# A change to a kernel

A Trainium2 kernel in raw Bass. Each change is traced through the code before it is run; then its result is given, and at the end why.

## The inputs

From the reference program:

~~~python
D_MODEL = 1024
BATCH = 1
SEQ = 512
DEPTH = 1
CHUNK = 64
N_HEADS = D_MODEL // 128
HEAD_DIM = 64
ATT_W = N_HEADS * HEAD_DIM
Q_BLOCK = 128
CONV_C = D_MODEL // 2
CONV_K = 31
PEER_HEADS = 8
PEER_DK = 128
PEER_DHALF = PEER_DK // 2
N_KEYS = 128
N_EXPERTS = N_KEYS * N_KEYS
PEER_TOPK = 16
PEER_BLOCK = 128
ALPHA = (2.0 * DEPTH) ** 0.25
BETA = (8.0 * DEPTH) ** -0.25
LN_EPS = 1e-5
SPLIT_SIZES = (ATT_W, ATT_W, ATT_W, N_HEADS, CONV_C, CONV_C, D_MODEL, D_MODEL)
IN_WIDTH = int(sum(SPLIT_SIZES))
kernel_name = "hybrid_fox_conformer_peer_block"
_drawn_inputs = setup_inputs
def setup_inputs(seed: int = 0) -> dict:
    key = jax.random.key(seed)
    ks = jax.random.split(key, 24)
    f32 = jnp.float32
    nrm = lambda k, shp: jax.random.normal(k, shp, f32)
    L, D = DEPTH, D_MODEL
    return {
        "x": nrm(ks[0], (BATCH, SEQ, D)),
        "c": nrm(ks[1], (BATCH, D)),
        "w_mod": nrm(ks[2], (L, D, 6 * D)) * (0.5 * D ** -0.5),
        "b_mod": nrm(ks[3], (L, 6 * D)) * 0.02,
        "w_in": nrm(ks[4], (L, D, IN_WIDTH)) * D ** -0.5,
        "b_f": jax.random.uniform(ks[5], (L, N_HEADS), f32, 1.0, 5.0),
        "conv_w": nrm(ks[6], (L, CONV_K, CONV_C)) * CONV_K ** -0.5,
        "conv_b": nrm(ks[7], (L, CONV_C)) * 0.02,
        "conv_ln_g": 1.0 + 0.02 * nrm(ks[8], (L, CONV_C)),
        "conv_ln_b": 0.02 * nrm(ks[9], (L, CONV_C)),
        "w_attn_out": nrm(ks[10], (L, ATT_W, D)) * (ATT_W ** -0.5 * BETA),
        "w_conv_out": nrm(ks[11], (L, CONV_C, D)) * (CONV_C ** -0.5 * BETA),
        "w_out": nrm(ks[12], (L, D, D)) * (D ** -0.5 * BETA),
        "ln1_g": 1.0 + 0.02 * nrm(ks[13], (L, D)),
        "ln1_b": 0.02 * nrm(ks[14], (L, D)),
        "peer_wq": nrm(ks[15], (L, D, PEER_HEADS * PEER_DK)) * D ** -0.5,
        "peer_sub_keys": nrm(ks[16], (L, 2, N_KEYS, PEER_DHALF)) * PEER_DHALF ** -0.5,
        "peer_u": nrm(ks[17], (L, N_EXPERTS, D)) * D ** -0.5,
        "peer_v": nrm(ks[18], (L, N_EXPERTS, D)) * BETA,
        "ln2_g": 1.0 + 0.02 * nrm(ks[19], (L, D)),
        "ln2_b": 0.02 * nrm(ks[20], (L, D)),
    }
def setup_inputs(seed=0):
    import zlib
    import numpy as np
    out = dict(_drawn_inputs(seed))
    spreads = {}
    factors = {'conv_b': 3.061, 'conv_ln_g': 3.967, 'conv_ln_b': 4.261, 'ln2_g': 2.835, 'ln2_b': 2.949}
    for name, (base, spread) in spreads.items():
        noise = np.random.default_rng([zlib.crc32(name.encode()), seed]).standard_normal(out[name].shape)
        drawn = base * np.exp(spread * noise) if base else spread * noise
        out[name] = __import__('jax').numpy.asarray(drawn.astype(out[name].dtype))
    for name, factor in factors.items():
        out[name] = (out[name] * factor).astype(out[name].dtype)
    return out
~~~

## The kernel

This version passes the check below. Parts that the changes do not touch are left out, as marked.

~~~python
from contextlib import ExitStack
import concourse.bass as bass
from concourse import mybir
F32 = mybir.dt.float32
F32R = mybir.dt.float32r
I32 = mybir.dt.int32
U32 = mybir.dt.uint32
ALU = mybir.AluOpType
ACT = mybir.ActivationFunctionType
AX = mybir.AxisListType.X
P = 128
D = 1024
T = 512
KD = D // P
TT = T // P
HEADS = 8
DH = 64
AW = HEADS * DH
AT = AW // P
CC = 512
CT = CC // P
TAPS = 31
PH = 8
NK = 128
TOPK = 16
HK = PH * TOPK
MODT = 6 * D // P
# ... lines 28 to 30 left out
HALF = D // 2
Q0, K0, F0, V0, C0, G0 = 0, 4, 8, 9, 13, 21
Y0, O0, W0, NBLK = 37, 45, 53, 61
RAW = 4
SPL = 3
STREAM = [("mod", m) for m in range(16)]
# ... lines 37 to 40 left out
AT_STREAM = {e: s for s, e in enumerate(STREAM)}
RECTS = [(0, 1, 16), (1, 1, 8), (2, 2, 5), (4, 4, 3), (8, 8, 1)]
NCAND = sum(na * nb for _, na, nb in RECTS)
CH = NK
GR = 8
LEAD = 16
# ... lines 47 to 52 stand in the diff
        KB = 1024
        base = (nc.sbuf_base + 31) // 32 * 32
        def sb(name, shape, dt, kb):
            return nc.alloc_sbuf_tensor_at(name, shape, dt, offset=base + int(kb * KB))
        def sem(name):
            return ctx.enter_context(nc.semaphore(name))
        bank = [ctx.enter_context(nc.psum_tensor(f"bank{i}", [P, 512], F32)) for i in range(8)]
# ... lines 60 to 79 left out
        gb = sb("gb", [P, KD, T], F32, 165)
        xn = sb("xn", [P, TT, D], F32, 149)
        uraw = sb("uraw", [P, KD, T], F32, 165)
        attT = sb("attT", [P, AT, T], F32, 181)
        frow = sb("frow", [HEADS, 4, T], F32, 189)
        cs = sb("cs", [P, D], F32, 197)
# ... lines 86 to 94 stand in the diff
        vraw = sb("vraw", [P, VR, HALF], F32, 168)
        vhi = sb("vhi", [P, VR, HALF], F32R, 176)
# ... lines 97 to 107 stand in the diff
        xfin = sb("xfin", [P, TT, D], F32, 72)
        rows2 = sb("rows2", [P, 3, D], F32, 88)
        cur = [201 * KB]
        def small(name, shape, dt):
            n = 4
            for s in shape[1:]:
                n *= s
            t = nc.alloc_sbuf_tensor_at(name, shape, dt, offset=base + cur[0])
            cur[0] += (n + 31) // 32 * 32
            return t
        ident = small("ident", [P, P], F32)
        iota = small("iota", [P, NK], F32)
        consts = small("consts", [P, P], F32)
        modc = small("modc", [P, MODT], F32)
        bmod = small("bmod", [P, MODT], F32)
        convw = small("convw", [P, CT, TAPS], F32)
        convv = small("convv", [P, 3, CT], F32)
        bf = small("bf", [HEADS, 1], F32)
        stats = small("stats", [P, TT, 2, 6], F32)
# ... lines 127 to 157 stand in the diff
        c_in = sem("c_in")
        raw_in = [sem(f"raw_in{i}") for i in range(RAW)]
        raw_free = sem("raw_free")
        blk_hi = sem("blk_hi")
        blk_lo = sem("blk_lo")
        blk_mm = sem("blk_mm")
        dch = sem("dch")
        ach = sem("ach")
        pch = sem("pch")
        const_r = sem("const_r")
# ... lines 168 to 217 left out
        sc_mm = sem("sc_mm")
        sc_read = sem("sc_read")
        gate_sub = sem("gate_sub")
        gate_exp = sem("gate_exp")
# ... lines 222 to 233 stand in the diff
        u_mm = sem("u_mm")
        gel_r = sem("gel_r")
        w_mul = sem("w_mul")
# ... lines 237 to 248 left out
        alone = sem("alone")
        class Chain:
            def __init__(self, eng, s):
                self.eng, self.s, self.n, self.turn = eng, s, 0, 0
            def link(self, ins):
                self.n += 1
                ins.then_inc(self.s, 1)
                self.eng.wait_ge(self.s, self.turn + self.n)
                if not isinstance(self.turn, int):
                    self.eng.sem_inc(alone, 1)
        def need(eng, s, value):
            if not isinstance(value, int) or value > 0:
                eng.wait_ge(s, value)
# ... lines 262 to 277 left out
        NG = CH // GR
        block = ctx.enter_context(nc.Block())
        @block.sync
        def _(sp):
            sp.dma_start(xres[:], x_pt).then_inc(x_in, 16)
            sp.dma_start(cs[:], cb.broadcast_to([P, D])).then_inc(c_in, 16)
            for dst, src in ((bmod[:], b_modc), (bf[:], b_fc), (convw[:], conv_wc), (convv[:], conv_vec)):
                sp.dma_start(dst, src).then_inc(small_in, 16)
            def stream(s):
                kind, n = STREAM[s]
                if s >= RAW:
                    sp.wait_ge(raw_free, s - RAW + 1)
                sp.dma_start(raw[:, s % RAW, :], w_modt[n] if kind == "mod" else wblk[n]).then_inc(raw_in[s % RAW], 16)
# ... lines 291 to 293 left out
            sp.wait_ge(f_ready, 1)
            for h in range(HEADS):
                sp.dma_start(qa[DH:DH + 1, h, :], frow[h:h + 1, 0, :]).then_inc(aug_in, 16)
                sp.dma_start(ka[DH + 1:DH + 2, h, :], frow[h:h + 1, 1, :]).then_inc(aug_in, 16)
            for s in range(s_f, s_y):
                stream(s)
            sp.wait_ge(o_mm, HEADS)
            sp.dma_start(xres[:], x_pt).then_inc(x_again, 16)
            for i in range(2):
                sp.dma_start(rows1[:, 1 + i, :], rows[i:i + 1].broadcast_to([P, D])).then_inc(row_in, 16)
            for s in range(s_y, len(STREAM)):
                stream(s)
            sp.wait_ge(const_r, 2)
# ... lines 307 to 309 left out
            def load_u(c, slot):
                need(sp, u_lo, c - RAW + 1)
                src = u_t[c] if isinstance(c, int) else u_t[bass.ds(c, 1)].rearrange("o p d -> (o p) d")
                sp.dma_start(raw[:, slot, :], src).then_inc(u_in[slot], 16)
            def load_v(g, k, half):
                n, c = half * GR + k, GR * g + k
                need(sp, v_lo, 16 * g + n - VR + 1)
                src = v_half[c, half] if isinstance(c, int) else \
# ... lines 318 to 327 stand in the diff
                        if with_u:
                            load_u(GR * g + LEAD + k, k % RAW)
# ... lines 330 to 341 stand in the diff
                sp.dma_start(rows2[:, 1 + i, :], rows[2 + i:3 + i].broadcast_to([P, D])).then_inc(fin_in, 16)
            for t in range(TT):
                sp.wait_ge(y_r, t + 1)
                sp.dma_start(out[t * P:(t + 1) * P, :], xfin[:, t, :]).then_inc(y_out, 16)
            sp.wait_ge(y_out, 16 * TT)
        @block.gpsimd
        def _(pool):
            ch = Chain(pool, pch)
# ... lines 350 to 355 left out
            nc.gpsimd.memset(hc[:, :, 0:TAPS - 1], 0.0).then_inc(const_r, 1)
# ... lines 357 to 364 left out
            ch.link(nc.gpsimd.tensor_scalar(conv[:, i, :], hc[:, i, 0:T], convw[:, i, 0:1], convv[:, 0, i:i + 1],
                                            ALU.mult, ALU.add))
            for k in range(1, TAPS):
                ch.link(nc.gpsimd.tensor_scalar(ptmp[:], hc[:, i, k:k + T], convw[:, i, k:k + 1], None, ALU.mult))
                ch.link(nc.gpsimd.tensor_tensor(conv[:, i, :], conv[:, i, :], ptmp[:], ALU.add))
            pool.nop().then_inc(conv_p, 1)
            pool.wait_ge(raw_free, AT_STREAM[("mod", MODT - 1)] + 1)
# ... lines 372 to 401 stand in the diff
        def _(act):
            ch = Chain(act, ach)
            def hi(n):
                s = AT_STREAM[("w", n)]
                act.wait_ge(raw_in[s % RAW], 16 * (s // RAW + 1))
                need(act, blk_mm, n - SPL + 1)
                nc.scalar.activation(whi[:, n % SPL, :], raw[:, s % RAW, :], ACT.Copy).then_inc(blk_hi, 1)
# ... lines 409 to 411 left out
            def act_parts(first):
                for kd in range(KD):
                    act.wait_ge(u_raw, first + kd + 1)
                    nc.scalar.activation(act_hi[:, kd, :], uraw[:, kd, :], ACT.Copy).then_inc(a_hi, 1)
# ... lines 416 to 421 left out
            for n in range(G0):
                hi(n + 2)
                if n < F0:
                    act.wait_ge(blk_mm, n + 1)
                    dst = qa if n < K0 else ka
                    for r in range(2):
                        ins = nc.scalar.activation(dst[0:DH, 2 * (n % 4) + r, :],
                                                   bank[z_bank[n]][r * DH:(r + 1) * DH, :], ACT.Copy,
                                                   scale=DH ** -0.5 if n < K0 else 1.0)
                    ins.then_inc(z_act, 1)
# ... lines 432 to 440 left out
                elif n >= C0 and (n - C0) % 2 == 1:
                    i = (n - C0) // 2
                    act.wait_ge(blk_mm, n + 1)
# ... lines 444 to 506 left out
            for n in range(W0, NBLK):
                if n + 2 < NBLK:
                    hi(n + 2)
                act.wait_ge(blk_mm, n + 1)
                nc.scalar.activation(qT[:, n - W0, :], bank[(n - W0) % 2][:, :], ACT.Copy).then_inc(z_act, 1)
            def part_u(c, slot):
# ... lines 513 to 547 stand in the diff
            def part_v(g, n):
                act.wait_ge(v_in[n % VR], 16 * (4 * g + n // VR + 1))
                need(act, v_mm, 16 * g + n - VR + 1)
                nc.scalar.activation(vhi[:, n % VR, :], vraw[:, n % VR, :], ACT.Copy).then_inc(v_hi, 1)
            def group(g, par, with_u, last):
                for k in range(GR):
                    cu = GR * g + LEAD + k
                    if with_u:
                        part_u(cu, k)
                    if k == 0:
                        part_w(GR * g + GR - 1, GR - 1)
                    part_v(g, k)
                    if with_u and k:
                        gelu(cu - 1, par * GR + k - 1)
                part_v(g, 8)
                part_v(g, 9)
                if with_u:
                    gelu(GR * g + LEAD + GR - 1, par * GR + GR - 1)
                part_v(g, 10)
                for k in range(GR):
                    if k + 11 < 16:
                        part_v(g, k + 11)
                    if k and not last:
# ... lines 571 to 579 stand in the diff
            group(NG - 1, 1, False, True)
            root(4)
        @block.vector
        def _(dve):
            ch = Chain(dve, dch)
# ... lines 585 to 589 left out
            def entry():
                s = done[0]
                kind, n = STREAM[s]
                dve.wait_ge(raw_in[s % RAW], 16 * (s // RAW + 1))
                if kind == "mod":
                    nc.vector.scalar_tensor_tensor(out=raw[:, s % RAW, :], in0=raw[:, s % RAW, :], scalar=1.0,
                                                   in1=cs[:], op0=ALU.mult, op1=ALU.mult,
                                                   accum_out=modc[:, n:n + 1]).then_inc(raw_free, 1)
                else:
                    dve.wait_ge(blk_hi, n + 1)
                    nc.vector.tensor_tensor(wlo[:, n % SPL, :], raw[:, s % RAW, :],
                                            whi[:, n % SPL, :].bitcast(F32), ALU.subtract).then_inc(raw_free, 1)
                done[0] += 1
            def norm(src, dst, roots):
# ... lines 604 to 610 left out
                nc.vector.tensor_scalar(sq[:, 0, :], mv[:, :, 1], EPS, None, ALU.add).then_inc(var_r, 1)
# ... lines 612 to 621 left out
            def modulate(sh, sc, first):
                for kd in range(KD):
                    dve.wait_ge(xT_mm, first + kd + 1)
                    nc.vector.tensor_scalar(uraw[:, kd, :], bank[kd][:, :], modc[:, sc + kd:sc + kd + 1],
                                            modc[:, sh + kd:sh + kd + 1], ALU.mult, ALU.add).then_inc(u_raw, 1)
# ... lines 627 to 738 left out
            for n in range(Y0, O0):
                until(n + 2)
                if (n - Y0) % 2 == 1:
# ... lines 742 to 753 left out
                    for r in range(2):
                        m = 2 * j + r
                        dve.wait_ge(a_hi, KD + m + 1)
# ... lines 757 to 798 left out
            modulate(24, 32, KD)
            until(NBLK - 1)
            def low_u(c, slot):
# ... lines 802 to 818 stand in the diff
                for o, w, i in zip(top, spare, idx):
# ... lines 820 to 833 stand in the diff
                    off = 0
                    for a, na, nb in RECTS:
                        shape = [P, PH, na, nb]
                        last = nc.vector.tensor_tensor(
                            dst[:, :, off:off + na * nb].rearrange("p h (a b) -> p h a b", b=nb),
                            src[:, :, 0, a:a + na].unsqueeze(3).broadcast_to(shape),
# ... lines 840 to 914 stand in the diff
                nc.vector.tensor_tensor(el[:, k, :], wf[:, k % 2, :], eh[:, k, :].bitcast(F32),
                                        ALU.subtract).then_inc(w_lo, 1)
            def low_v(g, n):
# ... lines 918 to 920 left out
            def add(g, half, first):
                for t in range(TT):
                    dve.wait_ge(pv_mm, 8 * g + 4 * half + t + 1)
                    need(dve, pv_add, 8 * g + 4 * half + t - 7)
                    dst = acc[:, t, half * HALF:(half + 1) * HALF]
                    if first:
                        nc.vector.tensor_copy(dst, bank[2 + t][:, :]).then_inc(pv_add, 1)
                    else:
                        nc.vector.tensor_tensor(dst, dst, bank[2 + t][:, :], ALU.add).then_inc(pv_add, 1)
            def group(g, par, with_u, first, last, last_row=False):
                for k in range(GR):
                    if with_u:
                        low_u(GR * g + LEAD + k, k)
                    if k == 0:
                        weigh(g, GR - 1, par * GR + GR - 1)
                        low_w(g, GR - 1)
                    low_v(g, k)
                    if k == 0 and first is not True:
                        add(g - 1, 1, first == "second")
                if last:
                    dve.wait_ge(w_mul, CH)
                    diagonals(dg2, 40)
                for n in range(8, 11):
                    low_v(g, n)
                add(g, 0, first is True)
                if last:
                    gate_row(rows2[:, 0, :], 0, 2)
                for k in range(GR):
                    if k + 11 < 16:
                        low_v(g, k + 11)
                    if k and not last:
# ... lines 952 to 964 stand in the diff
            group(NG - 1, 1, False, False, True)
            add(NG - 1, 1, False)
            dve.wait_ge(fin_in, 48)
            dve.wait_ge(g_row, 2)
            dve.wait_ge(pv_add, 8 * NG)
# ... lines 970 to 980 left out
            for t in range(TT):
                nc.vector.tensor_tensor(xfin[:, t, :], acc[:, t, :], rows2[:, 2, :], ALU.add).then_inc(y_r, 1)
        @block.tensor
        def _(pe):
            mm = nc.tensor.matmul
# ... lines 986 to 989 left out
            def transposes(turn):
                pe.wait_ge(xn_r, turn)
# ... lines 992 to 996 left out
            def low_ready(n):
                pe.wait_ge(raw_free, AT_STREAM[("w", n)] + 1)
            def tile(n, o):
# ... lines 1000 to 1004 left out
                last.then_inc(blk_mm, 1)
            def rows_block(n, b, o0):
                low_ready(n)
                for kk in range(2):
                    kd = 2 * b + kk
# ... lines 1010 to 1080 left out
            for n in range(Y0, O0):
# ... lines 1082 to 1091 left out
                last.then_inc(blk_mm, 1)
                pe.wait_ge(blk_mm, n + 1)
# ... lines 1094 to 1103 left out
            pe.wait_ge(a_lo, 2 * KD)
            for half in range(2):
                for b in range(4):
                    rows_block(O0 + 4 * half + b, b, 4 * half)
                pe.wait_ge(blk_mm, O0 + 4 * half + 4)
                pe.nop().then_inc(o1_mm, 1)
            transposes(2)
            pe.wait_ge(a_lo, 3 * KD)
            for h in range(PH):
                need(pe, z_act, len(by_act) + h - 1 if h > 1 else 0)
# ... lines 1114 to 1158 stand in the diff
                pe.wait_ge(w_lo, GR * g + k + 1)
                for t in range(TT):
                    if k == 0:
                        need(pe, pv_add, 8 * g + 4 * half + t - 3)
# ... lines 1163 to 1171 left out
            def group(g, with_u, last=False):
                for k in range(GR):
                    if with_u:
                        first_product(GR * g + LEAD + k, k)
                    second_product(g, k, 0)
                if last:
# ... lines 1178 to 1186 stand in the diff
            group(NG - 1, False, True)
def kernel(**inputs):
    import numpy as np
    import concourse.bacc as _bacc
# ... lines 1191 to 1200 left out
    gates = cbc + CC
# ... lines 1202 to 1232 left out
~~~

## The check

Each version is built for the chip and then run in the instruction-level simulator with its race detector on. The run must end, and the outputs must be finite and agree with the reference within bounds. A version can fail by a data race, a semaphore race, a deadlock, NaN or inf, wrong values, a read of memory that it has not written, or a refusal by the build. The simulator fills memory that was never written with NaN and refuses most reads of bytes that still belong to an earlier tile.

## Change 1, to the kernel above

~~~diff
--- before.py
+++ after.py
@@ -47,6 +47,11 @@
 TB = 64
 NTB = T // TB
 TOK = 4
+NBT = P // TOK
+OH = 4
+PRE_T, PRE_G = 8, 4
+PRE = TT * (PRE_T + PRE_G)
+PS = 12
 VR = 4
 def build(nc, x, cb, b_modc, w_modt, wblk, b_fc, conv_wc, conv_vec, keys_t, u_t, v_tab, rows, out):
     with ExitStack() as ctx:
@@ -86,9 +91,11 @@
         ptmp = sb("ptmp", [P, T], F32, 189)
         rbc = sb("rbc", [P, 4, T], F32, 189)
         qT = sb("qT", [P, PH, T], F32, 72)
+        gelz = sb("gelz", [P, PS, T], F32, 88)
         gel = sb("gel", [P, LEAD, T], F32, 88)
+        gback = sb("gback", [P, 4, 2, T], F32, 72)
         stage = sb("stage", [P, 2, NK, TB], F32, 120)
-        eq = sb("eq", [P, 2 * TOPK, NCAND], F32, 120)
+        eq = sb("eq", [P, 2, TOPK, NCAND], F32, 192)
         acc = sb("acc", [P, TT, D], F32, 120)
         eh = sb("eh", [P, GR, T], F32R, 136)
         el = sb("el", [P, GR, T], F32R, 152)
@@ -97,11 +104,9 @@
         vlo = sb("vlo", [P, VR, HALF], F32R, 184)
         gring = sb("gring", [P, 2, NTB, 2, TB], F32, 192)
         wf = sb("wf", [P, 2, T], F32, 56)
-        sc2 = sb("sc2", [P, 2 * PH, NK], F32, 184)
-        oneJ = sb("oneJ", [P, 2, TOK, NK], F32, 184)
-        oneI = sb("oneI", [P, 2, TOK, NK], F32, 188)
-        selT = sb("selT", [P, 3, T], F32, 192)
-        selI = sb("selI", [P, 2, T], I32, 68)
+        sc2 = sb("sc2", [P, 2 * PH, NK], F32, 112)
+        one = [sb(f"one{i}", [P, 2, TOK, NK], F32, kb) for i, kb in enumerate((184, 188, 112, 116))]
+        selT = sb("selT", [P, 3, P], F32, 199)
         outg = sb("outg", [P, TT, D], F32, 149)
         dg1 = sb("dg1", [P, KD, P], F32, 189)
         dg2 = sb("dg2", [P, KD, P], F32, 100)
@@ -127,31 +132,23 @@
         mv = small("mv", [P, TT, 2], F32)
         sq = small("sq", [P, 4, TT], F32)
         att_s = small("att_s", [P, 4, TT], F32)
-        jsel = small("jsel", [P, TOK], F32)
         assert cur[0] <= nc.sbuf_usable_end - base, cur[0]
         mask = sb("mask", [P, T], F32, 85.5)
-        keys = sb("keys", [P, 2 * NK], F32, 200)
-        tk = [120 + 7]
-        def scratch(name, shape, dt):
-            n = 4
-            for s in shape[1:]:
-                n *= s
-            t = sb(name, shape, dt, tk[0])
-            tk[0] += (n + 1023) // 1024
-            return t
-        sv = scratch("sv", [P, PH, 2, TOPK], F32)
-        si = scratch("si", [P, PH, 2, TOPK], U32)
-        sif = scratch("sif", [P, PH, 2, TOPK], F32)
-        cand = scratch("cand", [P, PH, NCAND], F32)
-        cand2 = scratch("cand2", [P, PH, NCAND], F32)
-        ecand = scratch("ecand", [P, PH, NCAND], F32)
-        cv = scratch("cv", [P, PH, TOPK], F32)
-        pos = scratch("pos", [P, PH, TOPK], U32)
-        posf = scratch("posf", [P, PH, TOPK], F32)
-        sel = scratch("sel", [P, 2, PH, TOPK], F32)
-        gsum = scratch("gsum", [P, 2, PH], F32)
-        assert tk[0] <= 168
+        keys = sb("keys", [P, 2 * NK], F32, 56)
+        sv = sb("sv", [P, PH, 2, TOPK], F32, 57)
+        si = sb("si", [P, PH, 2, TOPK], U32, 58)
+        sif = sb("sif", [P, PH, 2, TOPK], F32, 59)
+        cv = sb("cv", [P, PH, TOPK], F32, 68)
+        pos = sb("pos", [P, PH, TOPK], U32, 68.5)
+        posf = sb("posf", [P, PH, TOPK], F32, 69)
+        sel = sb("sel", [P, 2, PH, TOPK], F32, 69.5)
+        gsum = sb("gsum", [P, 2, PH], F32, 70.5)
+        selI = sb("selI", [P, 2, P], I32, 71)
+        cand = sb("cand", [P, PH, NCAND], F32, 184)
+        cand2 = sb("cand2", [P, PH, NCAND], F32, 186)
+        ecand = sb("ecand", [P, PH, NCAND], F32, 188)
         gates_dram = nc.dram_tensor("gates_by_key", [NTB, P, NK, TB], F32, kind="Internal").ap()
+        gel_dram = nc.dram_tensor("gelu_ahead", [PRE // 4, P, 4, T], F32, kind="Internal").ap()
         x1_dram = nc.dram_tensor("x_after_first", [TT, P, D], F32, kind="Internal").ap()
         small_in = sem("small_in")
         x_in = sem("x_in")
@@ -222,12 +219,15 @@
         sel_r = sem("sel_r")
         selT_mm = sem("selT_mm")
         selT_sb = sem("selT_sb")
-        sel_all = sem("sel_all")
-        oneJ_r = sem("oneJ_r")
-        oneI_r = sem("oneI_r")
+        eq_r = sem("eq_r")
+        eqm_r = sem("eqm_r")
+        one_r = sem("one_r")
+        onem_r = sem("onem_r")
         gt_mm = sem("gt_mm")
         gt_sb = sem("gt_sb")
         stage_out = [sem(f"stage_out{i}") for i in range(2)]
+        gel_out = sem("gel_out")
+        back_in = [sem(f"back_in{i}") for i in range(4)]
         u_in = [sem(f"u_in{i}") for i in range(RAW)]
         u_hi = sem("u_hi")
         u_lo = sem("u_lo")
@@ -318,10 +318,27 @@
                     v_half[bass.ds(c, 1), half].rearrange("o e d -> (o e) d")
                 sp.dma_start(vraw[:, n % VR, :], src).then_inc(v_in[n % VR], 16)
             sp.wait_ge(raw_free, len(STREAM))
-            for c in range(LEAD):
+            def store_gel(m, slot):
+                sp.wait_ge(gel_out, 16 * m + 16)
+                sp.wait_ge(gel_r, 4 * m + 4)
+                dst = gel_dram[m] if isinstance(m, int) else \
+                    gel_dram[bass.ds(m, 1)].rearrange("o p c t -> (o p) c t")
+                sp.dma_start(dst, gelz[:, 4 * slot:4 * slot + 4, :]).then_inc(gel_out, 16)
+            sp.sem_inc(gel_out, 16)
+            for c in range(PRE_T):
                 load_u(c, c % RAW)
+            store_gel(0, 0)
+            with sp.Fori(0, TT - 1) as it:
+                for i in range(PS // 4):
+                    for j in range(4):
+                        load_u(12 * it + (PRE_T + 4 * i + j), j)
+                    store_gel(3 * it + (1 + i), (1 + i) % 3)
+            for c in range(PRE - 4, PRE):
+                load_u(c, c % RAW)
+            for m in range(PRE // 4 - 2, PRE // 4):
+                store_gel(m, m % 3)
             for i in range(2):
-                sp.wait_ge(stage_out[i], 16 * NTB // 2)
+                sp.wait_ge(stage_out[i], 16 * (NTB // 2 + 1))
             def pair(it, with_u):
                 for g in (2 * it, 2 * it + 1):
                     for k in range(GR):
@@ -330,12 +347,12 @@
                         load_v(g, k, 0)
                     for k in range(GR):
                         load_v(g, k, 1)
-            pair(0, True)
-            with sp.Fori(1, NG // 2 - 1) as it:
+            for it in range(PRE // GR // 2):
+                pair(it, GR * 2 * it + LEAD >= PRE)
+            with sp.Fori(PRE // GR // 2, NG // 2 - 1) as it:
                 pair(it, True)
             pair(NG // 2 - 1, False)
             sp.wait_ge(w_mul, CH)
-            sp.wait_ge(sc_mm, TT)
             sp.wait_ge(x1_out, 16)
             sp.dma_start(xfin[:], x1_dram.rearrange("t p d -> p t d")).then_inc(fin_in, 16)
             for i in range(2):
@@ -372,30 +389,37 @@
             nc.gpsimd.memset(keys[:], 0.0).then_inc(const_r, 1)
             pool.wait_ge(x1_r, TT)
             pool.dma_start(x1_dram.rearrange("t p d -> p t d"), xres[:]).then_inc(x1_out, 16)
-            pool.wait_ge(sel_all, 1)
-            def one_hot(n, b):
-                need(pool, oneJ_r, n)
-                nc.gpsimd.tensor_copy(jsel[:], selT[:, 1, bass.ds(n * TOK, TOK)]).then_inc(pch, 1)
-                pool.wait_ge(pch, ch.n + n + 1)
-                need(pool, gt_mm, n - 1)
-                pool.sem_inc(alone, 1)
-                for j in range(TOK):
-                    ins = nc.gpsimd.tensor_scalar(oneJ[:, b, j, :], iota[:], jsel[:, j:j + 1], None, ALU.is_equal)
-                ins.then_inc(oneJ_r, 1)
-            one_hot(0, 0)
-            one_hot(1, 1)
-            with pool.Fori(1, T // TOK // 2) as it:
-                one_hot(2 * it, 0)
-                one_hot(2 * it + 1, 1)
+            def by_expert(t):
+                for h in range(PH):
+                    pool.wait_ge(eq_r, 8 * t + (h + 1))
+                    nc.gpsimd.tensor_tensor(eq[:, h % 2], eq[:, h % 2],
+                                            ecand[:, h, :].unsqueeze(1).broadcast_to([P, TOPK, NCAND]),
+                                            ALU.mult).then_inc(eqm_r, 1)
+            def by_gate(t):
+                for b in range(NBT):
+                    pool.wait_ge(one_r, NBT * t + (b + 1))
+                    row = one[b % OH][:, 1]
+                    nc.gpsimd.tensor_tensor(row, row,
+                                            selT[:, 2, b * TOK:(b + 1) * TOK].unsqueeze(2).broadcast_to([P, TOK, NK]),
+                                            ALU.mult).then_inc(onem_r, 1)
+            by_expert(0)
+            with pool.Fori(0, TT - 1) as it:
+                by_expert(it + 1)
+                by_gate(it)
+            by_gate(TT - 1)
             for i in range(2):
-                pool.wait_ge(stage_out[i], 16 * NTB // 2)
+                pool.wait_ge(stage_out[i], 16 * (NTB // 2 + 1))
             def load_g(pr, slot):
                 need(pool, w_mul, 2 * pr - 2)
                 src = gates_dram[:, :, bass.ds(2 * pr, 2), :].rearrange("b p i t -> p b i t")
                 pool.dma_start(gring[:, slot], src).then_inc(g_in[slot], 16)
-            load_g(0, 0)
-            load_g(1, 1)
-            with pool.Fori(1, CH // 4) as it:
+            for pr in range(PRE // 2):
+                load_g(pr, pr % 2)
+                if pr == 0:
+                    pool.wait_ge(gel_out, 16 * (PRE // 4 + 1))
+                pool.dma_start(gback[:, pr % 4], gel_dram[pr // 2, :, 2 * (pr % 2):2 * (pr % 2) + 2, :]
+                               ).then_inc(back_in[pr % 4], 16)
+            with pool.Fori(PRE // 4, CH // 4) as it:
                 load_g(2 * it, 0)
                 load_g(2 * it + 1, 1)
         @block.scalar
@@ -513,35 +537,56 @@
                 act.wait_ge(u_in[slot % RAW], 16 * (c // RAW + 1) if isinstance(c, int) else 4 * c + 16 - 4 * (slot % RAW))
                 need(act, u_mm, c - 1)
                 nc.scalar.activation(whi[:, slot % 2, :], raw[:, slot % RAW, :], ACT.Copy).then_inc(u_hi, 1)
-            def gelu(c, slot):
+            def gelu(c, slot, buf=gel):
                 act.wait_ge(u_mm, c + 1)
-                need(act, w_mul, c - LEAD + 1)
-                nc.scalar.activation(gel[:, slot, :], bank[slot % 2][:, :], ACT.Gelu_apprx_tanh).then_inc(gel_r, 1)
-            for t in range(TT):
-                for j in range(4):
-                    c = 4 * t + j
-                    part_u(c, c)
-                    if c:
-                        gelu(c - 1, c - 1)
-                act.wait_ge(gate_sub, t + 1)
-                nc.scalar.activation(sel[:, 1, :, :], cv[:], ACT.Exp).then_inc(gate_exp, 1)
-            gelu(LEAD - 1, LEAD - 1)
-            def gates(n, b, s, t0):
-                act.wait_ge(gt_mm, n + 1)
-                dst = stage[:, s, :, bass.ds(t0, TOK)].rearrange("p i t -> p t i")
-                nc.scalar.activation(dst, bank[2 + b][:, :].rearrange("p (t i) -> p t i", t=TOK),
+                if buf is gel:
+                    act.wait_ge(w_mul, c - LEAD + 1)
+                nc.scalar.activation(buf[:, slot, :], bank[slot % 2][:, :], ACT.Gelu_apprx_tanh).then_inc(gel_r, 1)
+            def ahead(c, p, last=False):
+                if not isinstance(c, int) or c:
+                    if (p - 1) % 4 == 0:
+                        act.wait_ge(gel_out, 4 * (c - 1 - (p - 1) % 4) - 16 if not isinstance(c, int)
+                                    else max(16, 4 * (c - 1) - 16))
+                    gelu(c - 1, (p - 1) % PS, gelz)
+                if not last:
+                    part_u(c + 1, (p + 1) % PS)
+            def gates(t, b):
+                s, t0 = b // (TB // TOK), b % (TB // TOK) * TOK
+                if t0 == 0:
+                    act.wait_ge(stage_out[s], 16 * t + 16)
+                act.wait_ge(gt_mm, NBT * t + (b + 1 + OH))
+                nc.scalar.activation(stage[:, s, :, t0:t0 + TOK].rearrange("p i t -> p t i"),
+                                     bank[2 + b % 2][:, :].rearrange("p (t i) -> p t i", t=TOK),
                                      ACT.Copy).then_inc(gt_sb, 1)
-            per = TB // TOK
-            for tb in range(NTB):
-                s = tb % 2
-                need(act, stage_out[s], 16 * (tb // 2))
-                with act.Fori(0, per // 2) as it:
-                    for b in range(2):
-                        gates(2 * it + (tb * per + b), b, s, it * 2 * TOK + b * TOK)
-                act.wait_ge(gt_sb, (tb + 1) * per)
-                act.dma_start(gates_dram[tb], stage[:, s]).then_inc(stage_out[s], 16)
+                if t0 == TB - TOK:
+                    act.wait_ge(gt_sb, NBT * t + (b + 1 + 2))
+                    dst = gates_dram[2 * t + s] if isinstance(t, int) else \
+                        gates_dram[bass.ds(2 * t + s, 1)].rearrange("o p i t -> (o p) i t")
+                    act.dma_start(dst, stage[:, s]).then_inc(stage_out[s], 16)
+            def selecting(t, c0, p0):
+                for j in range(PRE_T):
+                    ahead(c0 + j, p0 + j)
+                    if j == 5:
+                        act.wait_ge(gate_sub, t + 1)
+                        nc.scalar.activation(sel[:, 1, :, :], cv[:], ACT.Exp).then_inc(gate_exp, 1)
+            def laying(t, c0, p0, last):
+                for b in range(NBT):
+                    if b % 8 == 1:
+                        ahead(c0 + b // 8, p0 + b // 8, last and b > NBT - 8)
+                    gates(t, b)
+            act.sem_inc(gt_sb, 2)
             for i in range(2):
-                act.wait_ge(stage_out[i], 16 * NTB // 2)
+                act.sem_inc(stage_out[i], 16)
+            part_u(0, 0)
+            selecting(0, 0, 0)
+            with act.Fori(0, TT - 1) as it:
+                selecting(it + 1, 12 * it + PRE_T, PRE_T)
+                laying(it, 12 * it + 2 * PRE_T, 2 * PRE_T, False)
+            laying(TT - 1, PRE - PRE_G, PRE - PRE_G, True)
+            act.wait_ge(gel_out, 16 * (PRE // 4))
+            gelu(PRE - 1, (PRE - 1) % PS, gelz)
+            for i in range(2):
+                act.wait_ge(stage_out[i], 16 * (NTB // 2 + 1))
             def part_w(c, k):
                 act.wait_ge(w_mul, c + 1)
                 nc.scalar.activation(eh[:, k, :], wf[:, k % 2, :], ACT.Copy).then_inc(w_hi, 1)
@@ -571,9 +616,9 @@
                         part_w(GR * g + GR + k - 1, k - 1)
             for k in range(GR - 1):
                 part_w(k, k)
-            group(0, 0, True, False)
-            group(1, 1, True, False)
-            with act.Fori(1, NG // 2 - 1) as it:
+            for g in range(PRE // GR):
+                group(g, g % 2, GR * g + LEAD >= PRE, False)
+            with act.Fori(PRE // GR // 2, NG // 2 - 1) as it:
                 group(2 * it, 0, True, False)
                 group(2 * it + 1, 1, True, False)
             group(NG - 2, 0, False, False)
@@ -802,17 +847,20 @@
                 dve.wait_ge(u_hi, c + 1)
                 nc.vector.tensor_tensor(wlo[:, slot % 2, :], raw[:, slot % RAW, :],
                                         whi[:, slot % 2, :].bitcast(F32), ALU.subtract).then_inc(u_lo, 1)
-            def rest(lists, wide, top, idx, spare, free=None):
+            def best(lists, top, idx, spare, between, free=None):
                 for o, v in zip(top, lists):
                     last = nc.vector.max(o[:, 0:8], v)
                 link(last)
+                between()
                 for o, v, i in zip(top, lists, idx):
                     nc.vector.max_index(i[:, 0:8], o[:, 0:8], v)
+                between()
                 for o, v, w in zip(top, lists, spare):
                     last = nc.vector.match_replace(w, o[:, 0:8], v, NEG)
                 link(last)
                 if free is not None:
                     nc.vector.nop().then_inc(free, 1)
+                between()
                 for o, w in zip(top, spare):
                     last = nc.vector.max(o[:, 8:16], w)
                 link(last)
@@ -820,14 +868,21 @@
                     last = nc.vector.max_index(i[:, 8:16], o[:, 8:16], w)
                 link(last)
             both = [(h, s) for h in range(PH) for s in range(2)]
-            def select(t):
+            heads = range(PH)
+            def select(t, c0, p0):
+                split = [0]
+                def ahead():
+                    if split[0] < PRE_T:
+                        split[0] += 1
+                        low_u(c0 + split[0], (p0 + split[0]) % PS)
+                ahead()
+                need(dve, gt_mm, NBT * t - (NBT - OH) if isinstance(t, int) and t == 0 else NBT * t - (NBT - OH))
                 dve.wait_ge(sc_mm, t + 1)
                 dve.sem_inc(alone, 1)
-                rest([bank[4 + h // 2][:, (h % 2) * 256 + s * NK:(h % 2) * 256 + (s + 1) * NK] for h, s in both], NK,
+                best([bank[4 + h // 2][:, (h % 2) * 256 + s * NK:(h % 2) * 256 + (s + 1) * NK] for h, s in both],
                      [sv[:, h, s, :] for h, s in both], [si[:, h, s, :] for h, s in both],
-                     [sc2[:, 2 * h + s, :] for h, s in both], sc_read)
-                low_u(4 * t, 0)
-                low_u(4 * t + 1, 1)
+                     [sc2[:, 2 * h + s, :] for h, s in both], ahead, sc_read)
+                ahead()
                 link(nc.vector.tensor_copy(sif[:], si[:]))
                 link(nc.vector.tensor_scalar(sif[:, :, 0, :], sif[:, :, 0, :], float(NK), None, ALU.mult))
                 for src, dst in ((sv, cand), (sif, ecand)):
@@ -840,75 +895,84 @@
                             src[:, :, 1, 0:nb].unsqueeze(2).broadcast_to(shape), ALU.add)
                         off += na * nb
                 link(last)
-                heads = range(PH)
-                rest([cand[:, h, :] for h in heads], NCAND, [cv[:, h, :] for h in heads],
-                     [pos[:, h, :] for h in heads], [cand2[:, h, :] for h in heads])
+                best([cand[:, h, :] for h in heads], [cv[:, h, :] for h in heads],
+                     [pos[:, h, :] for h in heads], [cand2[:, h, :] for h in heads], lambda: None)
+                ahead()
                 nc.vector.tensor_copy(posf[:], pos[:])
                 link(nc.vector.tensor_copy(gsum[:, 1, :], cv[:, :, 0]))
                 nc.vector.tensor_tensor(cv[:], cv[:], gsum[:, 1, :].unsqueeze(2).broadcast_to([P, PH, TOPK]),
                                         ALU.subtract).then_inc(gate_sub, 1)
-                low_u(4 * t + 2, 2)
-                low_u(4 * t + 3, 3)
-                for h in range(0, PH, 2):
-                    shape = [P, 2, TOPK, NCAND]
-                    e3 = eq[:]
-                    for r in range(2):
-                        last = nc.vector.tensor_tensor(
-                            e3[:, r * TOPK:(r + 1) * TOPK, :],
-                            posf[:, h + r, :].unsqueeze(2).broadcast_to([P, TOPK, NCAND]),
-                            iota[:, 0:NCAND].unsqueeze(1).broadcast_to([P, TOPK, NCAND]), ALU.is_equal)
-                    link(last)
-                    for r in range(2):
-                        last = nc.vector.tensor_tensor(
-                            e3[:, r * TOPK:(r + 1) * TOPK, :], e3[:, r * TOPK:(r + 1) * TOPK, :],
-                            ecand[:, h + r, :].unsqueeze(1).broadcast_to([P, TOPK, NCAND]), ALU.mult)
-                    link(last)
-                    link(nc.vector.tensor_reduce(sel[:, 0, h:h + 2, :].rearrange("p h k -> p (h k)"), e3, AX, ALU.add))
+                def compare(h):
+                    shape = [P, TOPK, NCAND]
+                    nc.vector.tensor_tensor(eq[:, h % 2], posf[:, h, :].unsqueeze(2).broadcast_to(shape),
+                                            iota[:, 0:NCAND].unsqueeze(1).broadcast_to(shape),
+                                            ALU.is_equal).then_inc(eq_r, 1)
+                compare(0)
+                compare(1)
+                for h in heads:
+                    if h % 4 == 1:
+                        ahead()
+                    dve.wait_ge(eqm_r, 8 * t + (h + 1))
+                    link(nc.vector.tensor_reduce(sel[:, 0, h, :], eq[:, h % 2], AX, ALU.add))
+                    if h + 2 < PH:
+                        compare(h + 2)
                 dve.wait_ge(gate_exp, t + 1)
                 link(nc.vector.tensor_reduce(gsum[:, 0, :], sel[:, 1, :, :], AX, ALU.add))
                 link(nc.vector.reciprocal(gsum[:, 1, :], gsum[:, 0, :]))
                 nc.vector.tensor_tensor(sel[:, 1, :, :], sel[:, 1, :, :],
                                         gsum[:, 1, :].unsqueeze(2).broadcast_to([P, PH, TOPK]),
                                         ALU.mult).then_inc(sel_r, 1)
+                while split[0] < PRE_T:
+                    ahead()
+            def transposed(t):
                 dve.wait_ge(selT_mm, t + 1)
-                nc.vector.tensor_copy(selT[:, 0, bass.ds(t * P, P)], bank[2][:, 0:P])
-                link(nc.vector.tensor_copy(selT[:, 2, bass.ds(t * P, P)], bank[2][:, P:2 * P]))
+                nc.vector.tensor_copy(selT[:, 2, :], bank[2][:, P:2 * P])
+                link(nc.vector.tensor_copy(selI[:, 0, :], bank[2][:, 0:P]))
+                link(nc.vector.tensor_scalar(selI[:, 1, :], selI[:, 0, :], NK - 1, None, ALU.bitwise_and))
+                link(nc.vector.tensor_scalar(selI[:, 0, :], selI[:, 0, :], NK.bit_length() - 1, None,
+                                             ALU.logical_shift_right))
+                link(nc.vector.tensor_copy(selT[:, 0:2, :], selI[:]))
                 nc.vector.nop().then_inc(selT_sb, 1)
+            def one_hots(t, c0, p0, last):
+                for b in range(NBT):
+                    if b % 8 == 1 and not (last and b > NBT - 8):
+                        low_u(c0 + (b // 8 + 1), (p0 + b // 8 + 1) % PS)
+                    dve.wait_ge(gt_mm, NBT * t + (b + 1))
+                    row = one[b % OH]
+                    shape = [P, TOK, NK]
+                    for r in range(2):
+                        ins = nc.vector.tensor_tensor(
+                            row[:, r], iota[:].unsqueeze(1).broadcast_to(shape),
+                            selT[:, 1 - r, b * TOK:(b + 1) * TOK].unsqueeze(2).broadcast_to(shape), ALU.is_equal)
+                    ins.then_inc(one_r, 1)
+            low_u(0, 0)
             n0 = ch.n
-            select(0)
-            per_tile = ch.n - n0
-            with dve.Fori(1, TT) as it:
-                ch.turn, ch.n = (it - 1) * per_tile, ch.n
-                select(it)
+            select(0, 0, 0)
+            transposed(0)
+            per = ch.n - n0
+            with dve.Fori(0, TT - 1) as it:
+                ch.turn = it * per
+                select(it + 1, 12 * it + PRE_T, PRE_T)
+                one_hots(it, 12 * it + 2 * PRE_T, 2 * PRE_T, False)
+                dve.wait_ge(onem_r, NBT * it + NBT)
+                transposed(it + 1)
             ch.turn = 0
-            ch.n = n0 + TT * per_tile
-            link(nc.vector.tensor_copy(selI[:, 0, :], selT[:, 0, :]))
-            link(nc.vector.tensor_scalar(selI[:, 1, :], selI[:, 0, :], NK - 1, None, ALU.bitwise_and))
-            link(nc.vector.tensor_scalar(selI[:, 0, :], selI[:, 0, :], NK.bit_length() - 1, None,
-                                         ALU.logical_shift_right))
-            nc.vector.tensor_copy(selT[:, 0, :], selI[:, 0, :])
-            nc.vector.tensor_copy(selT[:, 1, :], selI[:, 1, :]).then_inc(sel_all, 1)
-            dve.wait_ge(sel_all, 1)
-            def one_hot(n, b):
-                need(dve, gt_mm, n - 1)
-                for j in range(TOK):
-                    last = nc.vector.tensor_scalar(oneI[:, b, j, :], iota[:], selT[:, 0, bass.ds(n * TOK + j, 1)],
-                                                   selT[:, 2, bass.ds(n * TOK + j, 1)], ALU.is_equal, ALU.mult)
-                last.then_inc(oneI_r, 1)
-            one_hot(0, 0)
-            one_hot(1, 1)
-            with dve.Fori(1, T // TOK // 2) as it:
-                one_hot(2 * it, 0)
-                one_hot(2 * it + 1, 1)
+            ch.n = n0 + TT * per
+            one_hots(TT - 1, PRE - PRE_G, PRE - PRE_G, True)
             def weigh(g, k, slot):
                 c = GR * g + k
-                dve.wait_ge(gel_r, c + 1)
+                if isinstance(c, int) and c < PRE:
+                    dve.wait_ge(back_in[c // 2 % 4], 16 * (c // 8 + 1))
+                    src = gback[:, c // 2 % 4, c % 2, :]
+                else:
+                    dve.wait_ge(gel_r, c + 1)
+                    src = gel[:, slot, :]
                 s = (k // 2) % 2
                 dve.wait_ge(g_in[s], 16 * (2 * g + k // 4 + 1))
                 need(dve, v_mm, 16 * g + k - 7)
                 need(dve, w_lo, c - 1)
                 nc.vector.tensor_tensor(wf[:, k % 2, :].rearrange("p (b t) -> p b t", t=TB),
-                                        gel[:, slot, :].rearrange("p (b t) -> p b t", t=TB),
+                                        src.rearrange("p (b t) -> p b t", t=TB),
                                         gring[:, s, :, k % 2, :], ALU.mult).then_inc(w_mul, 1)
             def low_w(g, k):
                 dve.wait_ge(w_hi, GR * g + k + 1)
@@ -952,13 +1016,13 @@
                         weigh(g + 1, k - 1, (1 - par) * GR + k - 1)
                         low_w(g + 1, k - 1)
             for i in range(2):
-                dve.wait_ge(stage_out[i], 16 * NTB // 2)
+                dve.wait_ge(stage_out[i], 16 * (NTB // 2 + 1))
             for k in range(GR - 1):
                 weigh(0, k, k)
                 low_w(0, k)
-            group(0, 0, True, True, False)
-            group(1, 1, True, "second", False)
-            with dve.Fori(1, NG // 2 - 1) as it:
+            for g in range(PRE // GR):
+                group(g, g % 2, GR * g + LEAD >= PRE, (True, "second", False)[min(g, 2)], False)
+            with dve.Fori(PRE // GR // 2, NG // 2 - 1) as it:
                 group(2 * it, 0, True, False, False)
                 group(2 * it + 1, 1, True, False, False)
             group(NG - 2, 0, False, False, False)
@@ -1114,45 +1178,61 @@
                 tile(W0 + h, bank[h % 2][:, :])
             pe.wait_ge(small_in, 96)
             pe.wait_ge(z_act, len(by_act) + PH)
-            def first_product(c, slot):
-                pe.wait_ge(u_lo, c + 1)
-                need(pe, gel_r, c - 1)
-                for kd in range(KD):
+            def first_product(c, slot, kds=range(KD)):
+                if kds[0] == 0:
+                    pe.wait_ge(u_lo, c + 1)
+                    need(pe, gel_r, c - 1)
+                for kd in kds:
                     w = slice(kd * P, (kd + 1) * P)
                     last = three(bank[slot % 2][:, :], whi[:, slot % 2, w], wlo[:, slot % 2, w],
                                  act_hi[:, kd, :], act_lo[:, kd, :], kd == 0, kd == KD - 1)
-                last.then_inc(u_mm, 1)
-            def sel_T(t):
-                pe.wait_ge(sel_r, t + 1)
-                need(pe, selT_sb, t)
-                for r in range(2):
-                    last = nc.tensor.transpose(bank[2][:, r * P:(r + 1) * P],
-                                               sel[:, r, :, :].rearrange("p h k -> p (h k)"), ident[:])
-                last.then_inc(selT_mm, 1)
-            for t in range(TT):
+                if kds[-1] == KD - 1:
+                    last.then_inc(u_mm, 1)
+            def retrieval_scores(t):
                 need(pe, sc_read, t)
                 for h in range(PH):
                     last = mm(bank[4 + h // 2][:, (h % 2) * 256:(h % 2 + 1) * 256], qT[:, h, t * P:(t + 1) * P],
                               keys[:], start=True, stop=True)
                 last.then_inc(sc_mm, 1)
-                for j in range(4):
-                    first_product(4 * t + j, 4 * t + j)
-                sel_T(t)
-            pe.wait_ge(selT_sb, TT)
-            def token_gates(n, b):
-                pe.wait_ge(oneJ_r, n + 1)
-                pe.wait_ge(oneI_r, n + 1)
-                need(pe, gt_sb, n - 1)
+            def sel_T(t):
+                pe.wait_ge(sel_r, t + 1)
+                pe.wait_ge(gt_sb, NBT * t + 2)
+                for r in range(2):
+                    last = nc.tensor.transpose(bank[2][:, r * P:(r + 1) * P],
+                                               sel[:, r, :, :].rearrange("p h k -> p (h k)"), ident[:])
+                last.then_inc(selT_mm, 1)
+            def token_gates(t, b):
+                n = NBT * t + b
+                pe.wait_ge(onem_r, n + 1)
+                pe.wait_ge(gt_sb, n + 1)
+                if b == 0:
+                    pe.wait_ge(selT_sb, t + 1)
+                row = one[b % OH]
                 for j in range(TOK):
-                    last = mm(bank[2 + b][:, j * NK:(j + 1) * NK], oneJ[:, b, j, :], oneI[:, b, j, :],
+                    last = mm(bank[2 + b % 2][:, j * NK:(j + 1) * NK], row[:, 0, j, :], row[:, 1, j, :],
                               start=True, stop=True)
                 last.then_inc(gt_mm, 1)
-            token_gates(0, 0)
-            token_gates(1, 1)
-            with pe.Fori(1, T // TOK // 2) as it:
-                token_gates(2 * it, 0)
-                token_gates(2 * it + 1, 1)
-            pe.wait_ge(gt_sb, T // TOK)
+            def selecting(t, c0, p0):
+                for j in range(PRE_T):
+                    first_product(c0 + j, (p0 + j) % PS)
+                    if j == PRE_T // 2 - 1 and t + 1 < TT:
+                        retrieval_scores(t + 1)
+            def laying(t, c0, p0):
+                for b in range(NBT):
+                    token_gates(t, b)
+                    if b % 2 == 1:
+                        first_product(c0 + b // 8, (p0 + b // 8) % PS, range(b % 8 - 1, b % 8 + 1))
+            pe.sem_inc(gt_mm, OH)
+            retrieval_scores(0)
+            selecting(0, 0, 0)
+            sel_T(0)
+            for t in range(TT - 1):
+                c0 = PRE_T + (PRE_T + PRE_G) * t
+                selecting(t + 1, c0, c0)
+                laying(t, c0 + PRE_T, c0 + PRE_T)
+                sel_T(t + 1)
+            laying(TT - 1, PRE - PRE_G, PRE - PRE_G)
+            pe.wait_ge(gt_sb, T // TOK + 2)
             def second_product(g, k, half):
                 n = half * GR + k
                 pe.wait_ge(v_lo, 16 * g + n + 1)
@@ -1178,9 +1258,9 @@
                     gate_row(dg2, 0, 2)
                 for k in range(GR):
                     second_product(g, k, 1)
-            group(0, True)
-            group(1, True)
-            with pe.Fori(1, NG // 2 - 1) as it:
+            for g in range(PRE // GR):
+                group(g, GR * g + LEAD >= PRE)
+            with pe.Fori(PRE // GR // 2, NG // 2 - 1) as it:
                 group(2 * it, True)
                 group(2 * it + 1, True)
             group(NG - 2, False)
~~~

### Trace

1. The diff, hunk by hunk.
- Constants: `NBT = 32`, `OH = 4`, `PRE = 4*12 = 48`, `PS = 12`.
- SBUF: `gelz` at 88, `gback` at 72, `eq` at 192, `sc2` at 112, `one` at 184/188/112/116, `selT` at 199. `keys` moves from 200 to 56, `sv`/`si`/`sif` to 57..60, `cv`..`selI` to 68..72, `cand`..`ecand` to 184..190.
- DRAM `gel_dram`; semaphores `eq_r`, `eqm_r`, `one_r`, `onem_r`, `gel_out`, `back_in`.
- SP: stores of `gelz`, loops from pair 3. Pool: multiplies for `eq` and `one`, loads of `gback`.
- ACT: `ahead`, `gates`. DVE: `select`, `transposed`, `one_hots`, `weigh` from `gback`. PE: `selecting` and `laying` on banks 0..3, scores on banks 4..7.

2. Sizes. NCAND = 16+8+10+12+8 = 54. `eq` is 2*16*54*4 = 6912 bytes, 192..198.75. `selT` is 1536 bytes, 199..200.5. `small` begins at 201, so both fit. `cand` takes 1728 bytes, inside its 2 KiB. `gelz` takes 24 KiB, 88..112, and meets `sc2` at 112 without overlap.

3. `one[0]`, `one[1]` cover `cand`..`ecand`, and `one[2]`, `one[3]` cover `sc2`. Does `select(t)` overwrite one-hots still in use? It waits `gt_mm >= 32*t - 28`. The count starts at 4, so at t = 2 the wait is 36 = 4+32, all of tile 0's products. In the other direction, `one_hots` follows `dve.wait_ge(eqm_r, 8 * t + (h + 1))` for every head, so Pool has finished with `ecand`. Both close.

4. One-hot ring. `dve.wait_ge(gt_mm, NBT * t + (b + 1))` at n = 4 needs 5 = 4+1, so product 0 is done before slot 0 is rewritten. PE waits `onem_r >= n+1`. Bank 2 + b%2: `gt_sb >= n+1` with a head start of 2 means gate n-2 was evacuated. `sel_T(1)` waits 34 = 2+32, and `token_gates` at b = 0 waits `selT_sb`. All close.

5. `stage`. ACT at t0 = 0 waits `16*t + 16`: at t = 1 that is 32, the start value plus tile 0's store. Its DMA waits `gt_sb >= 32t + b + 3`, all its copies. Closes.

6. Run-ahead deadlock. At t = 0 DVE issues `low_u(1..8)` inside `select`; PE's `laying(0)` starts with c = 16, which `select(1, 8, 8)` covered through c0+8 = 16. At b = 9 DVE gives c = 18, having given 17 at b = 1. ACT's `gelu(c-1)` at b = 9 needs a product that ended at b = 7. No cycle shows.

7. `gback`. Slot pr%4 is rewritten at pr = 4 after `load_g` waits `w_mul >= 6`; its readers were c = 0 and 1. `back_in[c // 2 % 4]` at c = 8 waits 32, its second load. `gel_out >= 16*13` covers all twelve stores. It overlays `qT`, whose readers ended before the `stage_out` waits could pass. Closes.

8. `keys` at 56..57. Who owned those bytes before? The declarations of `raw`, `whi`, `wlo`, `act_hi`, `act_lo` are among the lines left out, but the main loop fixes them. `act_hi` and `act_lo` are [P, 8, 512] fp32-sized, 32 KiB; `raw` is four 4 KiB slots, 16 KiB; `whi` and `wlo` are indexed `n % SPL` with SPL = 3, 12 KiB each. The sum is 72 KiB. In the main loop everything from 72 to 200 is already taken (`gel`, `acc`, `eh`, `el`, `vraw`, `vhi`, `vlo`, `gring`, and in its first groups `gback` at 72), so these five sit in 0..72 and fill it.

9. `wf` at 56..60 is live in that same loop, where only `slot % 2` of `whi`/`wlo` is used. The only dead bytes in 0..72 are the two third slots. So 56..60 is slot 2 of `whi` or `wlo`, and the earlier `selI` at 68..72 fits the other. The new `keys` lies in a third slot.

10. When is that slot last used? Projection blocks run to n = 60, and 59 % 3 = 2. `hi(59)` or its `wlo` subtraction writes it, and PE reads it in `tile(W0 + h, ...)` with h = 6.

11. When is `keys` written? Pool: `pool.wait_ge(raw_free, AT_STREAM[("mod", MODT - 1)] + 1)` then `nc.gpsimd.memset(keys[:], 0.0).then_inc(const_r, 1)`. That wait covers `cs` at 197..201, under the old address 200. Does it cover block 59? The middle of `STREAM` is left out, so the position of the last "mod" is not printed. `raw_free`, though, is incremented by DVE after the subtraction, never by PE after a product. Even with that entry near the very end, PE's read of slot 2 for block 59 has no edge to the memset; `hi(60)` waits only `blk_mm >= 58`. If the entry comes earlier, later `hi`/subtraction writes also overlap and destroy the zeros.

12. Could Pool's program order supply the edge? Before the memset Pool does the convolution and posts `conv_p`; the wait on `x1_r` stands after the memset. The W blocks come after x1, so nothing before the memset depends on them.

13. The key load itself: SP issues the whole stream, then `sp.wait_ge(const_r, 2)`. Its lines 307 to 309 are left out; PE's `pe.wait_ge(small_in, 96)` counts four small loads (64) plus two more, which fits the keys. The last `stream` call needs only `raw_free >= len(STREAM) - 3 - 1`, so it too bounds the split, not block 59's product. PE waits for `small_in` after issuing the tiles, which protects the keys' reader and not the slot's.

14. `sv`, `si`, `cv` and `selI` share the third slots also. They are written after `sc_mm`, which follows PE's `z_act` wait on all W blocks. These close; `keys` does not.

15. Weighing. Spaces, rings, banks and the deadlock check close. The certain fault is `keys` over the third split slot: Pool's memset is unordered against at least PE's reads there, on every schedule. Wrong scores could follow from lost zeros, but the race detector meets the overlap earlier. The residual doubt is the left-out placement, inferred from the space budget. The forecast is a data race.

Verdict before the run: it fails with a data race (chance of passing: 12 in 100).

### Result

The version failed with a data race.

~~~text
RaceCondition: Single-core race (core 0)
WRITE(keys_115) without proper synchronization with prior op READ(whi_52) which is PE instruction #1398, but this WRITE is only synchronized with PE instructions through #1386.
Prior Instruction I-8896 :  PE Matmult out=[dt.float32@bank7_set:[[512, 128], [1, 512]]] in=[dt.float32r@whi_52_set+2048:[[3072, 128], [1, 512]], dt.float32r@act_lo_50_set+1408:[[4096, 128], [1, 128]]] start_tensor_calc=False stop_tensor_calc=False tile_size=(128, 128) tile_position=(0, 0) 
Current Instruction I-1453 :  PL Memset wait:S[raw_free]>=101 out=[dt.float32@keys_115_set:[[256, 128], [1, 256]]] mode=Const constant=0  update:S[const_r]++1
~~~

## Trying a fix

Step 11 found it: the memset of `keys_115` waits only for `raw_free` >= 101, while PE #1398 still reads slot 2 of `whi_52` (offset 2048). The repair must wait for the last block product, `blk_mm` >= `NBLK`, after queueing the `x1_dram` copy, which needs no such delay.

~~~diff
--- before.py
+++ after.py
@@ -387,7 +387,8 @@
             pool.nop().then_inc(conv_p, 1)
             pool.wait_ge(raw_free, AT_STREAM[("mod", MODT - 1)] + 1)
-            nc.gpsimd.memset(keys[:], 0.0).then_inc(const_r, 1)
             pool.wait_ge(x1_r, TT)
             pool.dma_start(x1_dram.rearrange("t p d -> p t d"), xres[:]).then_inc(x1_out, 16)
+            pool.wait_ge(blk_mm, NBLK)
+            nc.gpsimd.memset(keys[:], 0.0).then_inc(const_r, 1)
             def by_expert(t):
                 for h in range(PH):
~~~

Count 61 follows PE's reads of both third slots and, through them, their writers, so no later block can destroy the zeros. SP has issued the whole stream before it waits for `const_r`, and PE asks for the keys only after the last tile, so no cycle shows. Left-out lines might add a wait on `const_r`, and the first race may have hidden another among the many new overlays. Chance of passing: 77 in 100.

The patched version passed the check.

The pass confirms the moved memset: no race, and no wait cycle through `const_r`. The patch cures the fault, and does not only quiet the check; it was not run on a chip. "The repair must wait for the last block product" is too strong: slot 2 is last used by block 59, so a count of 60 covers it. The patch gives up the early zeroing, and all that SP issues after its wait for `const_r`, the first `load_u` calls included, now also comes after the last block product. Queueing the `x1_dram` copy first was not tested alone.

## Why change 1 failed

A buffer's first write must follow the last read and the last write of its new bytes by their earlier owner. At 200 the `raw_free` guard fitted `cs`, which DVE reads in the "mod" entries; at 56 it takes a count that follows PE's last read there, such as one of finished products. A chip is exposed to harm (not run): the Trainium skill's architecture overview says engines run in parallel and synchronize only through semaphores.

The trace in hindsight. The forecast of a data race was right. Step 11 decided it, on the placement reached in steps 8 to 10, which inferred the address of `whi` from a space budget; the message confirms it. Step 11 left the position of the last "mod" entry open; the wait of 101 settles it at index 100. Eight entries then remain, likely blocks 53 to 60, so `hi` for 53, 56 and 59 could also have overwritten the zeros. The trace took block 59's read as its example, while the message names an earlier one, likely block 50; the missing edge is the same. The patched version passed with the remaining overlays and rings unchanged, which agrees with the trace's finding that they close.

To carry over. When a buffer moves to a new address, recheck the wait before its first write against the last access, read or write, that the earlier owner makes to the new bytes: here a count raised after the low-part subtraction did not show that PE had finished reading the high part.
